# A change to a kernel

A Trainium2 kernel in raw Bass. Each change is traced through the code before it is run; then its result is given, and at the end why.

## The inputs

From the reference program:

~~~python
D_MODEL = 1024
BATCH = 1
SEQ = 512
DEPTH = 1
DEC_BATCH = 1
DEC_SEQ = 32
PAST_LEN = 128
CHUNK = 64
N_HEADS = D_MODEL // 128
HEAD_DIM = 64
V_DIM = 2 * HEAD_DIM
QK_WIDTH = N_HEADS * 2 * HEAD_DIM
V_WIDTH = N_HEADS * V_DIM
ROT_DIM = HEAD_DIM // 4
ROPE_THETA = 500000.0
ATTN_SCALE = HEAD_DIM ** -0.5
Q_BLOCK = 128
POOL_WINDOWS = (2, 4, 8, 16)
N_POOL_GROUPS = 4
POOL_WIDTH = D_MODEL // 2
POOL_GROUP_DIM = POOL_WIDTH // N_POOL_GROUPS
POOL_BUF = max(POOL_WINDOWS) - 1
N_EXPERT_GROUPS = 4
EXPERTS_PER_GROUP = 4
N_EXPERTS = N_EXPERT_GROUPS * EXPERTS_PER_GROUP
EXPERT_TOP_K = 2
EXPERT_HIDDEN = D_MODEL // 2
IN_WIDTH = POOL_WIDTH + 2 * QK_WIDTH + V_WIDTH + 2 * D_MODEL
IN_SPLITS = (POOL_WIDTH, POOL_WIDTH + QK_WIDTH, POOL_WIDTH + 2 * QK_WIDTH, POOL_WIDTH + 2 * QK_WIDTH + V_WIDTH)
RMS_EPS = 1e-6
kernel_name = 'hybrid_pool_diffattn_hiermoe_stream_step'
~~~

The reference program's inputs, by name, type and shape:

~~~text
x_prompt: float32 [1, 512, 1024]
x_sample: float32 [1, 32, 1024]
cache_k: float32 [1, 1, 128, 8, 128]
cache_v: float32 [1, 1, 128, 8, 128]
state_pool: float32 [1, 1, 15, 512]
norm_mix_g: float32 [1, 1024]
w_in: float32 [1, 1024, 5632]
b_gate: float32 [1, 2048]
lambda_q1: float32 [1, 64]
lambda_k1: float32 [1, 64]
lambda_q2: float32 [1, 64]
lambda_k2: float32 [1, 64]
subln_g: float32 [1, 128]
pool_w: float32 [1, 4, 128, 128]
pool_scale: float32 [1, 512]
w_pool_branch: float32 [1, 512, 1024]
w_attn_branch: float32 [1, 1024, 1024]
w_out: float32 [1, 1024, 1024]
norm_ffn_g: float32 [1, 1024]
w_router_group: float32 [1, 1024, 4]
b_router_group: float32 [1, 4]
w_router_expert: float32 [1, 4, 1024, 4]
b_router_expert: float32 [1, 4, 4]
w_expert_gate: float32 [1, 16, 1024, 512]
w_expert_up: float32 [1, 16, 1024, 512]
w_expert_down: float32 [1, 16, 512, 1024]
final_norm_g: float32 [1024]
~~~

## The kernel

This version passes the check below. Parts that the changes do not touch are left out, as marked.

~~~python
import math
from contextlib import ExitStack
import concourse.bass as bass
import numpy as np
from concourse import mybir
F32 = mybir.dt.float32
F32R = mybir.dt.float32r
I32 = mybir.dt.int32
ALU = mybir.AluOpType
ACT = mybir.ActivationFunctionType
AX = mybir.AxisListType
P = 128
D = 1024
KD = D // P
SEQ, DEC, PAST = 512, 32, 128
TOK = SEQ + DEC
HALF = TOK // 2
NT = 5
LAST = P - DEC
HEADS, HD, CHUNK = 8, 64, 64
# ... lines 21 to 24 left out
SCALE = HD ** -0.5
LAM_INIT = 0.8 - 0.6 * math.exp(-0.3 * 0)
ROT, THETA = 16, 500000.0
EXPERTS, EG, EPG, HID = 16, 4, 4, 512
Q0, GATE0 = POOLW, POOLW + 3 * D
NEG = -1e30
# ... lines 31 to 40 left out
RA, S, RM = 4, 4, 24
C_ID, C_COS, C_SIN, C_INV, C_TRI, C_ONE = 0, 128, 288, 448, 508, 636
C_IOTA, C_VAL, C_LIST, C_STEP, C_TILE, C_NONE, C_SLOT, C_W = (
# ... lines 44 to 51 left out
    for col, f in ((C_COS, np.cos), (C_SIN, np.sin)):
# ... lines 53 to 72 left out
def build(nc, a, o):
    base0 = nc.sbuf_base
    base0 = (base0 + 63) // 64 * 64
    K = 1024
# ... lines 77 to 89 left out
    with ExitStack() as ctx:
        sem = lambda n: ctx.enter_context(nc.semaphore(n))
# ... lines 92 to 94 left out
        small = region(52 * K)
        cst = small("cst", [P, C_W])
        bg = small("bg", [P, 16])
        psc = small("psc", [P, NG])
        sbg = small("sbg", [P, 1])
        lamv = at("lamv", 98 * K, [P, 4, HD])
        gk = at("gk", 97 * K, [P, KD])
        lame = small("lame", [P, 2])
        nlam = small("nlam", [P, 1])
# ... lines 104 to 117 stand in the diff
        rb = small("rb", [P, EG + EXPERTS])
        idn = small("idn", [P, 2], I32)
        ydn = at("ydn", 98 * K + 128, [P, 2], I32)
        wgh = at("wgh", 98 * K, [P, NT, 2], F32R)
        wgl = at("wgl", 98 * K + 64, [P, NT, 2])
        over = small("over", [P, 1], I32)
        keep = small("keep", [P, NT])
        kept = small("kept", [P, NT], I32)
        ids = small("ids", [P, 1], I32)
        sum15 = small("sum15", [P, 2])
        root15 = small("root15", [P, 1])
        HR = 58 * K + 64
# ... lines 130 to 136 stand in the diff
        kl = hr("kl", [P, SEQ], F32R)
        kth = hr("kth", [P, 2 * P], F32R)
        ktl = hr("ktl", [P, 2 * P], F32R)
        vv = hr("vv", [P, NT + 1, 2, P], F32R)
        vh, vl = vv[:, :, 0, :], vv[:, :, 1, :]
        ath = hr("ath", [P, 4, P], F32R)
        atl = hr("atl", [P, 4, P], F32R)
        assert hr.pos[0] <= 99 * K, hr.pos[0]
# ... lines 145 to 178 left out
        att = at("att", 99 * K, [P, NT, HEADS, P])
# ... lines 180 to 213 left out
        clamped = at("clamped", 96 * K + 256, [P, NT, P])
# ... lines 215 to 218 left out
        ps = ctx.enter_context(nc.psum_tensor("ps", [P, 8, 512], F32))
# ... lines 220 to 225 left out
        dch, ach = sem("dve_chain"), sem("act_chain")
# ... lines 227 to 234 left out
        tr_mm, tr_hi, tr_lo, sc_mm, nb_done, exp_done, am_done, ta_mm, ath_done, atl_done, av_mm, av_ev = (
            sem(n) for n in ("tr_mm", "tr_hi", "tr_lo", "sc_mm", "nb_done", "exp_done", "am_done", "ta_mm",
                             "ath_done", "atl_done", "av_mm", "av_ev"))
        sq_done, cl_done, an_done, at_mm, at_hi, at_lo = sem("sq_done"), sem("clamp_done"), sem("an_done"), sem("at_mm"), sem("at_hi"), sem("at_lo")
# ... lines 239 to 263 left out
        id_m = cst[:, C_ID:C_ID + P]
        col = lambda t: slice(P * t, P * t + P) if t < 4 else slice(TOK - P, TOK)
# ... lines 266 to 274 left out
        for i in range(4):
# ... lines 276 to 279 left out
            if i == 3:
                jobs.append(("last", 0, []))
# ... lines 282 to 284 left out
        GB0 = H0 + 4 * HEADS
        AB0 = GB0 + 8
        O0 = AB0 + 8
        NCH = O0 + 8
        LAST_ROWS, MAP = (next(j for j, (s, i, _) in enumerate(jobs) if (s, i) == v) for v in (("last", 0), ("pl", 1)))
        act_jobs = [j for j, (s, _, _) in enumerate(jobs) if s != "pA"]
# ... lines 291 to 296 stand in the diff
        LAST_TILE = ORDER[-1]
        HALVES = (slice(0, HD), slice(HD, P))
# ... lines 299 to 305 stand in the diff
                return 512 if n == jobs[MAP][2][0] else SLOT
            return WH if n < GB0 else SLOT
        def later_source(n):
            if n < AB0:
                m, q = divmod(n - GB0, 2)
# ... lines 311 to 337 left out
        def _(sp):
# ... lines 339 to 346 left out
            sp.dma_start(x[0:LAST, 4, :], xp[SEQ - LAST:SEQ]).then_inc(x_in[4], 16)
            sp.dma_start(x[LAST:P, 4, :], xs).then_inc(x_in[4], 16)
# ... lines 349 to 397 left out
            def head_out(g):
                sp.wait_ge(rope_done, g + 1)
                sp.sem_inc(sp_go, 1)
                for j, (dp, ds) in enumerate(((new_k, new_ks), (new_v, new_vs))):
                    c = slice(P * (j + 1), P * (j + 2))
                    sp.dma_start(dp[:, g, :].rearrange("(t p) c -> p t c", p=P), qkv[:, 0:4, c]).then_inc(kv_out, 16)
                    sp.dma_start(ds[:, g, :], qkv[LAST:P, 4, c]).then_inc(kv_out, 16)
# ... lines 405 to 431 left out
            early = [4] + list(range(9, RM - 2))
# ... lines 433 to 466 left out
            with sp.If(more > 0):
                with sp.Fori(0, (ROWS - EXPERTS) // 2) as eh:
                    first = sp.snap((2 * eh) % EXPERTS)
# ... lines 470 to 565 left out
        def _(act):
            def hi(n, w=None):
# ... lines 568 to 582 left out
                nc.scalar.activation(split_slot(n)[0][:, 0:w], rawA[:, n % RA, 0:w], ACT.Copy).then_inc(hi_done, 1)
            split = [0]
            def split_to(n):
                while split[0] <= n:
                    hi(split[0])
                    split[0] += 1
            def root(rows, t, scratch, done, src=x):
                roots[0] += 1
                nc.scalar.activation(scratch, src[rows, t, :], ACT.Square, accum_out=rsx[rows, t:t + 1]).then_inc(ach, 1)
                act.wait_ge(ach, roots[0])
                nc.scalar.activation(rsx[rows, t:t + 1], rsx[rows, t:t + 1], ACT.Sqrt, scale=1.0 / D,
                                     bias=eps[rows]).then_inc(done, 1)
# ... lines 595 to 607 left out
            def rows_hi(t):
# ... lines 609 to 613 left out
                nc.scalar.activation(hTh[:, :, c0:c0 + n0].rearrange("p (b k) n -> p b k n", b=2), v,
                                     ACT.Copy).then_inc(xt_hi, 1)
# ... lines 616 to 624 left out
            nc.scalar.activation(U[:, :, BUF + SEQ:US], ps[:, 6, :].rearrange("p (g n) -> p g n", g=4)[:, :, 0:BUF],
                                 ACT.Copy).then_inc(st_ev, 1)
            act.wait_ge(lam_s, 1)
            nc.scalar.activation(lame[:], lame[:], ACT.Exp).then_inc(lam_e, 1)
            act.wait_ge(w_small, 15 * 16)
            for j, (stage, i, chunks) in enumerate(jobs):
# ... lines 631 to 642 left out
                if stage == "u":
                    early, late = (ps[:, b + 2 * h:b + 2 * h + 2, :] for h in range(2))
# ... lines 645 to 647 left out
                    nc.scalar.activation(U[:, 2 * i:2 * i + 2, US:UW], late[:, :, n1:n1 + DEC], ACT.Copy).then_inc(ws_act, 1)
                elif stage == "gA":
# ... lines 650 to 653 left out
                    if i == 0:
                        act.wait_ge(pool_done, 1)
                        nc.scalar.activation(ddh[:], dd[:], ACT.Copy).then_inc(dh_done, 1)
                elif stage == "last":
                    nc.scalar.activation(pst[96:P, :, :], ps[96:P, b:b + 2, :], ACT.Copy).then_inc(ws_act, 1)
# ... lines 659 to 664 left out
            def hi_head(q, n, rnd, w=WH):
# ... lines 666 to 671 left out
                nc.scalar.activation(wh[:, sl, 0:w], rawA[:, sl, 0:w], ACT.Copy).then_inc(hi_done, 1)
            def evacuate(h, tiles=range(NT)):
                for t in tiles:
# ... lines 675 to 678 left out
                    if t == 0 and not (isinstance(h, int) and h == 0):
                        act.wait_ge(kv_out, 64 * h)
                        act.wait_ge(tr_lo, 2 * h)
                        act.wait_ge(vlo_done, h)
                    nc.scalar.activation(qkv[:, t, :], ps[:, t, 0:384], ACT.Copy).then_inc(acc_ev, 1)
            def square(g, t):
# ... lines 685 to 724 stand in the diff
                nc.scalar.activation(vh[:, NT, :], ckv[:, 1, :], ACT.Copy).then_inc(vhi_done, 1)
                act.wait_ge(tr_mm, 2 * g + 1)
                nc.scalar.activation(qh[:, 0:SEQ], ps[:, 5, :], ACT.Copy)
                nc.scalar.activation(kh[:], ps[:, 6, :], ACT.Copy).then_inc(tr_hi, 1)
                act.wait_ge(tr_mm, 2 * g + 2)
                nc.scalar.activation(qh[:, SEQ:TOK], ps[:, 7, LAST:P], ACT.Copy)
# ... lines 731 to 744 stand in the diff
                else:
                    act.wait_ge(gb_mm, b // 2 + 1)
                nc.scalar.activation(gate[:, b, :].rearrange("p (h n) -> p h n", h=2),
                                     ps[:, 2 * (b % 2):2 * (b % 2) + 2, 0:HALF], ACT.Copy).then_inc(gb_ev, 1)
            act.sem_inc(sq_done, NT)
            split_to(H0 + 5)
            act.wait_ge(out_done, 32)
            evacuate(0)
            def head(h, w_next=WH):
# ... lines 754 to 763 stand in the diff
            head(1)
            with act.Fori(2, HEADS - 1) as h:
                head(h)
# ... lines 767 to 782 stand in the diff
            warm(ACT.Sqrt)
            act.wait_ge(ms_done, 1)
            nc.scalar.activation(rsa[:], rsa[:], ACT.Sqrt, scale=1.0 / P).then_inc(rt_done, 1)
            split_to(AB0 + 1)
            def gate_part(b, h):
# ... lines 788 to 792 left out
                nc.scalar.activation(gate[:, b, tc], ps[:, 2 * (b % 2) + h, 0:tc.stop - tc.start], ACT.Copy).then_inc(gb_ev, 1)
            for b in (6, 7):
                gate_part(b, 0)
            for t in range(NT):
# ... lines 797 to 802 left out
                nc.scalar.activation(hTh[:, :, c0:c0 + n0].rearrange("p (b k) n -> p b k n", b=2), v,
                                     ACT.Copy, scale=sbg[:, 0:1]).then_inc(at_hi, 1)
            split_to(AB0 + 3)
            for c in range(KD):
                if c == 0:
                    act.wait_ge(gb_ev, KD + 2)
                nc.scalar.activation(gate[:, c, :], gate[:, c, :], ACT.Sigmoid, bias=bg[:, KD + c:KD + c + 1]).then_inc(gate_done, 1)
            for m in range(4):
                split_to(AB0 + 2 * m + (4 if m < 3 else 5))
                for b in ((slice(2 * m, 2 * m + 2),) if m < 3 else (slice(6, 7), slice(7, 8))):
                    act.wait_ge(ab_sum, m + 1 if m < 3 else b.stop - 3)
                    nc.scalar.activation(mh[:, b, :], mA[:, b, :], ACT.Copy).then_inc(ab_hi, 1)
            nc.scalar.activation(decm_hi, mA[:, :, SEQ:TOK], ACT.Copy).then_inc(ab_hi, 1)
            split_to(NCH - 1)
            def m_hi_split(n, par, c, rnd, first=False):
# ... lines 818 to 823 left out
                nc.scalar.activation(wh[:, (c + 1) % S, :], rawM[:, slot, :], ACT.Copy).then_inc(m_hi, 1)
            for s in range(2 * NT):
# ... lines 826 to 829 left out
                nc.scalar.activation(rsq[:, 512 * (s % 2):512 * (s % 2) + 512], x[:, t, hs], ACT.Square, scale=D ** -0.5,
                                     accum_out=ssx[:, t, m:m + 1]).then_inc(ach, 1)
# ... lines 832 to 836 left out
                nc.scalar.activation(h2T[:, 4 * (s % 2):4 * (s % 2) + 4, :],
                                     ps[:, 4 + s % 2, :].rearrange("p (k n) -> p k n", k=4), ACT.Copy).then_inc(h2_ev, 1)
                if m:
                    act.wait_ge(ach, roots[0])
                    act.wait_ge(eps_added, 1)
                    nc.scalar.activation(rsx[:, i:i + 1], ssx[:, t, 1:2], ACT.Sqrt, bias=ssx[:, t, 0:1]).then_inc(rt_done, 1)
# ... lines 843 to 846 left out
            nc.scalar.activation(rt[:, 8:13, :], rt[:, 8:13, :], ACT.Exp).then_inc(ge_done, 1)
            warm(ACT.Silu)
            def first_rows_hi():
                for b in range(2):
                    act.wait_ge(xg_mm, b + 1)
                    nc.scalar.activation(xh[:, 4 * b:4 * b + 4, :], ps[:, 2 + b, :].rearrange("p (k n) -> p k n", k=4),
                                         ACT.Copy).then_inc(xg_hi, 1)
            def rows_hi(i, par):
                act.wait_ge(xg_mm, i + 2)
                nc.scalar.activation(xh[:].rearrange("p (b k) n -> p b k n", b=2),
                                     ps[:, 2:4, :].rearrange("p b (k n) -> p b k n", k=4), ACT.Copy).then_inc(xg_hi, 1)
            def item(ip, par, row=None, final=False):
# ... lines 859 to 873 left out
                for half in range(2):
# ... lines 875 to 877 left out
                    nc.scalar.activation(hh[:, 2 * half:2 * half + 2, :],
                                         ps[:, 4, 256 * half:256 * half + 256].rearrange("p (k n) -> p k n", k=2),
                                         ACT.Copy).then_inc(hid_hi, 1)
# ... lines 881 to 890 left out
                for b in range(2):
                    nc.scalar.activation(yb[:, par, 512 * b:512 * b + 512], ps[:, 5 + b, :], ACT.Copy,
                                         scale=lw[:, row]).then_inc(y_ev, 1)
# ... lines 894 to 900 left out
            def finish(ip):
# ... lines 902 to 911 left out
                for b in range(2):
# ... lines 913 to 915 left out
                    nc.scalar.activation(sq15[:, hs], yb[:, 1, hs], ACT.Square, accum_out=sum15[:, b:b + 1]).then_inc(ach, 1)
                act.wait_ge(rs15, 1)
                act.wait_ge(ach, roots[0])
                nc.scalar.activation(root15[:], sum15[:, 1:2], ACT.Sqrt, scale=1.0 / D, bias=sum15[:, 0:1]).then_inc(f_rt, 1)
                act.wait_ge(rs15, 2)
                nc.scalar.activation(yb[:, 0, 0:512], xg[:, 1, 0:512], ACT.Copy, scale=root15[:]).then_inc(y15_done, 1)
# ... lines 922 to 931 left out
        def _(dve):
            V = nc.vector
            links = [0]
            def link(ins, base=0):
# ... lines 936 to 941 stand in the diff
                h, l = split_slot(n)
                V.tensor_tensor(l[:, 0:w], rawA[:, n % RA, 0:w], h[:, 0:w].bitcast(F32),
                                ALU.subtract).then_inc(lo_done, 1)
            split = [0]
            def split_to(n):
                while split[0] <= n:
                    lo(split[0])
                    split[0] += 1
            V.memset(eps[:], EPS).then_inc(eps_done, 1)
            V.memset(U[:, :, 0:BUF], 0.0).then_inc(pad_done, 1)
            V.memset(shift[:, 0:1], math.log(MAP_SCALE))
            V.memset(shift[:, 1:2], 0.0)
# ... lines 954 to 971 left out
            for t in range(NT):
# ... lines 973 to 978 left out
                V.tensor_tensor(ol, v, oh, ALU.subtract).then_inc(xt_lo, 1)
                split_to(FIRST_SPLITS[t])
            dve.wait_ge(w_small, 15 * 16)
            for i in range(2):
                ins = V.scalar_tensor_tensor(out=lamv[:, 2 * i, :], in0=lamv[:, 2 * i, :], scalar=1.0,
                                             in1=lamv[:, 2 * i + 1, :], op0=ALU.mult, op1=ALU.mult,
                                             accum_out=lame[:, i:i + 1])
# ... lines 986 to 989 left out
            V.scalar_tensor_tensor(out=nlam[:], in0=lame[:, 1:2], scalar=-LAM_INIT, in1=lame[:, 0:1],
                                   op0=ALU.add, op1=ALU.subtract).then_inc(lam_done, 1)
# ... lines 992 to 1015 left out
            for j, (stage, i, chunks) in enumerate(jobs):
# ... lines 1017 to 1023 left out
                if (stage, i) == ("gA", 1):
                    dve.wait_ge(dh_done, 1)
                    V.tensor_tensor(ddl[:], dd[:], ddh[:].bitcast(F32), ALU.subtract).then_inc(dl_done, 1)
                if stage == "pl":
                    dve.wait_ge(ws_act, count(act_jobs, j))
                    for c in range(2):
                        g = 2 * i + c
                        ins = V.scalar_tensor_tensor(out=pll[:, g, :].rearrange("p (h n) -> p h n", h=2), in0=acc[:, c],
                                                     scalar=psc[:, g:g + 1],
                                                     in1=plh[:, g, :].bitcast(F32).rearrange("p (h n) -> p h n", h=2),
                                                     op0=ALU.mult, op1=ALU.subtract)
# ... lines 1035 to 1043 left out
                        V.tensor_tensor(mv[:, 1], acc[:, 1], gv[:, 1], ALU.mult).then_inc(ws_dve, 1)
            def lo_head(q, n, w=WH):
                sl = (H0 + q) % S
# ... lines 1047 to 1088 stand in the diff
                                ALU.add).then_inc(dec_done, 1)
            def rope(g, lk):
                v = qkv[:, :, 0:256].rearrange("p t (g d) -> p t g d", g=4)
# ... lines 1092 to 1096 left out
                V.tensor_tensor(tmp[0], x1, cos, ALU.mult)
                V.tensor_tensor(tmp[1], x2, sin, ALU.mult)
                V.tensor_tensor(tmp[2], x2, cos, ALU.mult)
# ... lines 1100 to 1106 stand in the diff
                dve.wait_ge(tr_hi, 2 * g + 1)
                V.tensor_tensor(ql[:, 0:SEQ], ps[:, 5, :], qh[:, 0:SEQ].bitcast(F32), ALU.subtract)
                V.tensor_tensor(kl[:], ps[:, 6, :], kh[:].bitcast(F32), ALU.subtract).then_inc(tr_lo, 1)
                dve.wait_ge(tr_hi, 2 * g + 2)
# ... lines 1111 to 1122 stand in the diff
            d1 = links[0] + per_head - per_tail
            def head(h, w_next=WH):
                n = H0 + 4 * h
                first = isinstance(h, int) and h == 1
                base = 0 if first else d1 + per_head * (h - 2)
# ... lines 1128 to 1137 stand in the diff
                    clamp(h - 2, 0, lk)
                attend(h - 1, lambda k: lo_head(k % 4, n + k, WH if k == 3 else w_next), lk)
                assert links[0] == (d1 if first else per_head)
            head(1)
            with dve.Fori(2, HEADS - 1) as h:
                head(h)
# ... lines 1144 to 1155 stand in the diff
            dve.wait_ge(sq_done, NT * (HEADS + 1))
            link(V.tensor_scalar(rsa[:], ssb[:], full, 1.0 / SQ_SCALE, ALU.min, ALU.mult))
            V.tensor_scalar(fin[:], ssb[:], full, 2.0 ** -20, ALU.is_lt, ALU.mult)
            V.tensor_scalar(rsa[:], rsa[:], P * EPS * SQ_SCALE, None, ALU.add).then_inc(ms_done, 1)
            dve.wait_ge(rt_done, NT + 1)
            link(V.reciprocal(rsa[:], rsa[:]))
            link(V.tensor_tensor(rsa[:], rsa[:], fin[:], ALU.mult))
            def scaled(t):
                V.tensor_tensor(att[:, t], att[:, t], rsa[:, t, :].unsqueeze(2).broadcast_to([P, HEADS, P]),
                                ALU.mult).then_inc(an_done, 1)
            def attention_lo(t):
                dve.wait_ge(at_hi, t + 1)
                v, oh, ol = rows_lo(t, AT_BANKS[t])
                V.scalar_tensor_tensor(out=ol, in0=v, scalar=sbg[:, 0:1], in1=oh, op0=ALU.mult,
                                       op1=ALU.subtract).then_inc(at_lo, 1)
# ... lines 1171 to 1182 left out
            for m in range(4):
# ... lines 1184 to 1198 left out
                V.tensor_tensor(mA[:, 2 * m:2 * m + 2, :], mA[:, 2 * m:2 * m + 2, :], gt[:], ALU.add).then_inc(ab_sum, 1)
                dve.wait_ge(ab_hi, m + 1)
                V.tensor_tensor(ml[:, 2 * m:2 * m + 2, :], mA[:, 2 * m:2 * m + 2, :],
                                mh[:, 2 * m:2 * m + 2, :].bitcast(F32), ALU.subtract).then_inc(ab_lo, 1)
            for c in range(2):
                r = lambda v: v.rearrange("p (h n) -> p h n", h=2)
                link(V.tensor_tensor(r(gt[:, c, :]), ps[:, 4 + 2 * c:6 + 2 * c, 0:HALF], r(gate[:, 6 + c, :]), ALU.mult))
                V.tensor_tensor(mA[:, 6 + c, :], mA[:, 6 + c, :], gt[:, c, :], ALU.add).then_inc(ab_sum, 1)
            for c in range(2):
                dve.wait_ge(ab_hi, 4 + c)
                V.tensor_tensor(ml[:, 6 + c, :], mA[:, 6 + c, :], mh[:, 6 + c, :].bitcast(F32), ALU.subtract).then_inc(ab_lo, 1)
# ... lines 1210 to 1213 left out
            def add_half(s):
# ... lines 1215 to 1217 left out
                if t < 4:
                    V.tensor_tensor(x[:, t, hs], ps[:, s % 4, :], x[:, t, hs], ALU.add).then_inc(o_ev, 1)
                else:
                    link(V.tensor_tensor(x[LAST:P, t, hs], ps[2 * DEC:LAST, s % 4, :], x[LAST:P, t, hs], ALU.add))
                    V.tensor_tensor(x[LAST:P, t, hs], ps[LAST:P, s % 4, :], x[LAST:P, t, hs], ALU.add).then_inc(o_ev, 1)
# ... lines 1223 to 1234 left out
            def m_lo_split(c):
                dve.wait_ge(m_hi, c + 1)
                sl = (c + 1) % S
                V.tensor_tensor(wl[:, sl, :], rawM[:, c, :], wh[:, sl, :].bitcast(F32), ALU.subtract).then_inc(m_lo, 1)
# ... lines 1239 to 1247 left out
            V.tensor_scalar(ssx[:, :, 0], ssx[:, :, 0], EPS, None, ALU.add).then_inc(eps_added, 1)
            dve.wait_ge(gb_in, 32)
            for i in range(NT):
                if i == NT - 1:
                    normal_rows(i - 1)
                    dve.wait_ge(lg_mm, 2 * NT - 1)
                    early = lg[:, 0:NT - 1, :]
# ... lines 1255 to 1285 left out
            V.tensor_tensor(ra[1][:], chosen[:, 0], chosen[:, 1], ALU.add).then_inc(sel_done, 1)
            kt = lambda r, n: r.unsqueeze(3).broadcast_to([P, 2, NT, n])
            row = lambda c, n: cst[:, c:c + n].unsqueeze(1).unsqueeze(1).broadcast_to([P, 2, NT, n])
            values = cst[:, C_LIST:C_LIST + 2 * NT].rearrange("p (k t) -> p k t", k=2)
# ... lines 1290 to 1398 left out
            def finish(ip):
# ... lines 1400 to 1422 left out
                V.reciprocal(root15[:], root15[:]).then_inc(rs15, 1)
# ... lines 1424 to 1437 left out
        def _(pe):
            T = nc.tensor
# ... lines 1440 to 1553 left out
            def project(h, j, after={}):
                n = H0 + 4 * h + j // 2
                sl, k = (H0 + j // 2) % S, j % 2
                if k == 0:
                    pe.wait_ge(lo_done, n + 1)
                wc = slice(384 * k, 384 * k + 384)
                for t in range(NT):
                    if j == 0:
                        pe.wait_ge(acc_ev, NT * (h - 1) + t + 1)
                        if t == 4:
                            pe.wait_ge(dec_done, h)
                    if t < 4:
                        ins = three(ps[:, t, 0:384], hTh[:, j, col(t)], hTl[:, j, col(t)], wh[:, sl, wc], wl[:, sl, wc],
                                    j == 0, j == KD - 1)
                    else:
                        both = dec[:, 2 * DEC * j:2 * DEC * j + P]
                        T.matmul(ps[:, t, 0:384], both, wh[:, sl, wc], start=j == 0, stop=False)
                        ins = T.matmul(ps[:, t, 0:384], both, wl[:, sl, wc], start=False, stop=j == KD - 1)
                    if j == KD - 1 and t < 4:
                        ins.then_inc(acc_mm, 1)
                    if t == NT - 1 and k == 1:
                        ins.then_inc(mm_done, 1)
                    if t in after:
                        after[t]()
# ... lines 1578 to 1629 stand in the diff
            def head(h):
                if isinstance(h, int) and h == 1:
# ... lines 1632 to 1646 stand in the diff
            head(HEADS - 1)
            def gate_block(b, after={}):
                if b < 2:
                    pe.wait_ge(acc_ev, NT * (HEADS - 1) + 2 * b + 2)
                else:
                    pe.wait_ge(gb_ev, b - 1)
                for k in range(KD):
                    n = GB0 + 2 * (b // 2) + k // 4
                    if k % 4 == 0:
                        pe.wait_ge(lo_done, n + 1)
                    c0 = 256 * (k % 4) + P * (b % 2)
                    for h in range(2):
                        tc = slice(HALF * h, HALF * (h + 1))
                        ins = three(ps[:, 2 * (b % 2) + h, 0:HALF], wh[:, n % S, c0:c0 + P], wl[:, n % S, c0:c0 + P],
                                    hTh[:, k, tc], hTl[:, k, tc], k == 0, k == KD - 1)
                    if b % 2 and k == 3:
                        ins.then_inc(mm_done, 1)
                    if k == KD - 1:
# ... lines 1665 to 1691 stand in the diff
                    ins = T.transpose(ps[:, AT_BANKS[t] + k // 4, P * (k % 4):P * (k % 4 + 1)], att[:, t, k, :], id_m)
                ins.then_inc(at_mm, 1)
            def gate_part(b, h, after={}):
# ... lines 1695 to 1697 left out
                for k in range(KD):
                    n = GB0 + 2 * (b // 2) + k // 4
# ... lines 1700 to 1925 left out
~~~

## The check

Each version is built for the chip and then run in the instruction-level simulator with its race detector on. The run must end, and the outputs must be finite and agree with the reference within bounds. A version can fail by a data race, a semaphore race, a deadlock, NaN or inf, wrong values, a read of memory that it has not written, or a refusal by the build. The simulator fills memory that was never written with NaN and refuses most reads of bytes that still belong to an earlier tile. The race detector takes semaphore waits and drains, with what follows from them, as order. Queue order serves between TensorE's matmuls and transposes, except in the row-tile case below; on another engine it does not order a compute instruction's write after an earlier compute instruction's read, whatever the distance. It also counts as data races, when nothing orders them, two engines on one PSUM bank and 32-partition quadrant, reads included; two matmuls from different row tiles of one tiling mode into one bank and quadrant; and two Pool instructions in which different Q7 cores both read or both write the same 16 partitions, the cores being counted from each operand's start partition. A wait on an engine's compute instruction covers its earlier compute instructions. Most reads of SBUF or PSUM bytes last written under another tensor's name are refused, padding included.

## Change 1, to the kernel above

~~~diff
--- before.py
+++ after.py
@@ -104,14 +104,14 @@
         eps = small("eps", [P, 1])
         warmed = small("warmed", [P, 1])
         rsx = small("rsx", [P, NT])
-        mx = small("mx", [P, 2, 2])
-        nb = small("nb", [P, 2, 2])
-        esum = small("esum", [P, 2, 2])
-        rinv = small("rinv", [P, 2, 2])
+        mx = small("mx", [P, 2, 2, 2])
+        nb = small("nb", [P, 2, 2, 2])
+        esum = small("esum", [P, 2, 2, 2])
+        rinv = small("rinv", [P, 2, 2, 2])
         rsa = small("rsa", [P, NT, HEADS])
         ssb = small("ssb", [P, NT, HEADS])
         shift = small("shift", [P, 2])
-        ratio = small("ratio", [P, 2])
+        ratio = small("ratio", [P, 2, 2])
         wgt = small("wgt", [P, NT, 2])
         idi = small("idi", [P, ROWS + 2], I32)
         wr = small("wr", [P, KD, EG + EXPERTS])
@@ -130,7 +130,7 @@
         assert small.pos[0] <= HR, small.pos[0]
         hr = region(HR)
         qkv = hr("qkv", [P, NT, 384])
-        E = [hr("E0", [P, 2, 384]), hr("E1", [P, 2, 512])]
+        E = [hr("E0", [P, 2, 512]), hr("E1", [P, 2, 512])]
         qh = hr("qh", [P, TOK], F32R)
         ql = hr("ql", [P, TOK], F32R)
         kh = hr("kh", [P, SEQ], F32R)
@@ -291,6 +291,11 @@
         dve_jobs = [j for j, (s, _, _) in enumerate(jobs) if s in ("pl", "pA")]
         count = lambda js, j: sum(1 for v in js if v <= j)
         WH = 768
+        GROUPS = ((0, 2), (1, 4), (3,))
+        NGR = len(GROUPS)
+        PLACE = {0: 384, 2: 0, 1: 0, 4: 256, 3: 0}
+        def keys_at(t):
+            return slice(PLACE[t], PLACE[t] + (P * (t + 1) if t < 4 else 2 * P))
         FINAL = (0, 4, 1, 2, 3)
         AT_BANKS = (4, 6, 4, 6, 4)
         TOKEN_PARTS = (slice(0, 2 * P), slice(2 * P, TOK))
@@ -299,7 +304,6 @@
         X_BANKS, FIRST_SPLITS = (4, 0, 6, 2, 4), (-1, 0, 1, 2, 3)
         U_CUT = 2 * P
         U_HALVES = (slice(0, U_CUT), slice(U_CUT, TOK))
-        GATE_BLOCKS = {1: (2,), 3: (3,), 5: (4,)}
         IDLE = (3, 2, 24, 6, 24, 0)
         def words(n):
             if n < H0:
@@ -685,40 +689,34 @@
                 act.wait_ge(cl_done, 2 * g + (1 if t < 3 else 2))
                 nc.scalar.activation(clamped[:, t, :], clamped[:, t, :], ACT.Square, scale=SQ_SCALE,
                                      accum_out=ssb[:, t, bass.ds(g, 1)]).then_inc(sq_done, 1)
-            def step(g, s, split_next=None, early=None):
-                if s < NT and not (isinstance(g, int) and g == 0):
-                    square(g - 1, s)
-                if s >= 2:
-                    act.wait_ge(av_mm, NT * g + s - 1)
-                    act.wait_ge(sq_done, NT * g + s - 1)
-                    nc.scalar.activation(att[:, s - 2, g, :], ps[:, 7, 0:P], ACT.Copy, scale=rinv[:, s % 2, 0:1])
-                    nc.scalar.activation(clamped[:, s - 2, :], ps[:, 7, P:2 * P], ACT.Copy,
-                                         scale=rinv[:, s % 2, 0:1]).then_inc(av_ev, 1)
-                if split_next is not None:
-                    split_next()
-                if early is not None:
-                    early()
-                if 1 <= s <= NT:
-                    kb = s if s < NT else 2
-                    act.wait_ge(ta_mm, NT * g + s)
-                    nc.scalar.activation(ath[:, 0:kb, :], ps[:, 7, 0:kb * P].rearrange("p (k n) -> p k n", k=kb),
-                                         ACT.Copy).then_inc(ath_done, 1)
-                if s < NT:
-                    n = P * (s + 1) if s < 4 else 2 * P
-                    if s >= 2:
-                        act.wait_ge(ta_mm, NT * g + s - 1)
-                    elif not (isinstance(g, int) and g == 0):
-                        act.wait_ge(ta_mm, NT * g)
-                    for m in range(2):
-                        act.wait_ge(nb_done, 2 * NT * g + 2 * s + m + 1)
-                        ins = nc.scalar.activation(E[s % 2][:, m, 0:n], ps[:, 5 + m, 0:n], ACT.Exp,
-                                                   bias=nb[:, s % 2, m:m + 1], scale=SCALE,
-                                                   accum_out=esum[:, s % 2, m:m + 1])
-                    ins.then_inc(exp_done, 1)
-            def attend(g, nxt, gate_blocks={}, early=None, behind=None):
+            def output(g, i):
+                for c, t in enumerate(GROUPS[i]):
+                    if c == 0:
+                        act.wait_ge(av_mm, NGR * g + i + 1)
+                        act.wait_ge(sq_done, NT * g + max(GROUPS[i]) + 1)
+                    scale = rinv[:, i % 2, c, 0:1]
+                    nc.scalar.activation(att[:, t, g, :], ps[:, 7, 2 * P * c:2 * P * c + P], ACT.Copy, scale=scale)
+                    ins = nc.scalar.activation(clamped[:, t, :], ps[:, 7, 2 * P * c + P:2 * P * c + 2 * P], ACT.Copy, scale=scale)
+                ins.then_inc(av_ev, 1)
+            def probs_hi(g, i):
+                act.wait_ge(ta_mm, NGR * g + i + 1)
+                nc.scalar.activation(ath[:], ps[:, 7, :].rearrange("p (k n) -> p k n", k=4), ACT.Copy).then_inc(ath_done, 1)
+            def exponentials(g, i):
+                if i == 2:
+                    act.wait_ge(ta_mm, NGR * g + 1)
+                elif not (isinstance(g, int) and g == 0):
+                    act.wait_ge(ta_mm, NGR * g)
+                for m in range(2):
+                    act.wait_ge(nb_done, 2 * NGR * g + 2 * i + m + 1)
+                    for c, t in enumerate(GROUPS[i]):
+                        ins = nc.scalar.activation(E[i % 2][:, m, keys_at(t)], ps[:, 5 + m, keys_at(t)], ACT.Exp,
+                                                   bias=nb[:, i % 2, m, c:c + 1], scale=SCALE,
+                                                   accum_out=esum[:, i % 2, c, m:m + 1])
+                ins.then_inc(exp_done, 1)
+            def attend(g, nxt, early=None, last=False):
                 act.wait_ge(acc_ev, NT * (g + 1))
                 if not (isinstance(g, int) and g == 0):
-                    act.wait_ge(av_mm, NT * g)
+                    act.wait_ge(av_mm, NGR * g)
                 act.wait_ge(ckv_in, 32 * (g + 1))
                 act.wait_ge(dec_done, g + 1)
                 nc.scalar.activation(vh[:, 0:NT, :], qkv[:, :, 2 * P:3 * P], ACT.Copy)
@@ -731,14 +729,32 @@
                 nc.scalar.activation(kth[:], ps[:, 7, P:3 * P], ACT.Copy).then_inc(tr_hi, 1)
                 nxt(3)
                 nxt(4)
-                for s in range(NT):
-                    for b in gate_blocks.get(s, ()):
-                        gate_block(b)
-                    step(g, s, (lambda: nxt(5)) if s == 2 and not behind else None, early if s == NT - 1 else None)
-                    if behind and s in (2, 3):
-                        nxt(s + 3)
-                for b in gate_blocks.get(NT, ()):
-                    gate_block(b)
+                first = isinstance(g, int) and g == 0
+                if not first:
+                    for t in range(3):
+                        square(g - 1, t)
+                exponentials(g, 0)
+                if last:
+                    gate_block(2)
+                if not first:
+                    for t in range(3, NT):
+                        square(g - 1, t)
+                if not last:
+                    nxt(5)
+                probs_hi(g, 0)
+                exponentials(g, 1)
+                if last:
+                    nxt(5)
+                output(g, 0)
+                if last:
+                    gate_block(3)
+                if early is not None:
+                    early()
+                probs_hi(g, 1)
+                exponentials(g, 2)
+                if last:
+                    nxt(6)
+                    gate_block(4)
             def gate_block(b):
                 if b % 2:
                     act.wait_ge(mm_done, GB0 + b + 1)
@@ -754,10 +770,11 @@
                 n = H0 + 4 * h
                 first = isinstance(h, int) and h == 1
                 if not first:
-                    step(h - 2, NT)
+                    output(h - 2, 1)
+                    probs_hi(h - 2, 2)
                 hi_head(2, n + 2, h)
                 if not first:
-                    step(h - 2, NT + 1)
+                    output(h - 2, 2)
                 attend(h - 1, lambda k: hi_head(k % 4, n + k, h + k // 4, WH if k == 3 else w_next),
                        early=lambda: evacuate(h, (0,)))
                 evacuate(h, range(1, NT))
@@ -767,16 +784,18 @@
             head(HEADS - 1, SLOT)
             act.wait_ge(ws_dve, len(dve_jobs))
             split[0] = GB0 + 2
-            step(HEADS - 2, NT)
+            output(HEADS - 2, 1)
+            probs_hi(HEADS - 2, 2)
             split_to(GB0 + 2)
             gate_block(0)
-            step(HEADS - 2, NT + 1)
+            output(HEADS - 2, 2)
             gate_block(1)
-            attend(HEADS - 1, lambda k: split_to({3: GB0 + 3, 4: GB0 + 5, 5: GB0 + 6, 6: GB0 + 7}[k]), GATE_BLOCKS, behind=True)
-            step(HEADS - 1, NT)
+            attend(HEADS - 1, lambda k: split_to({3: GB0 + 3, 4: GB0 + 5, 5: GB0 + 6, 6: GB0 + 7}[k]), last=True)
+            output(HEADS - 1, 1)
+            probs_hi(HEADS - 1, 2)
             for t in range(3):
                 square(HEADS - 1, t)
-            step(HEADS - 1, NT + 1)
+            output(HEADS - 1, 2)
             gate_block(5)
             for t in range(3, NT):
                 square(HEADS - 1, t)
@@ -936,6 +955,9 @@
                 links[0] += 1
                 ins.then_inc(dch, 1)
                 dve.wait_ge(dch, base + links[0])
+            def mark(ins):
+                links[0] += 1
+                ins.then_inc(dch, 1)
             def lo(n):
                 dve.wait_ge(hi_done, n + 1)
                 w = words(n)
@@ -1047,42 +1069,44 @@
                 dve.wait_ge(hi_done, n + 1)
                 V.tensor_tensor(wl[:, sl, 0:w], rawA[:, sl, 0:w], wh[:, sl, 0:w].bitcast(F32),
                                 ALU.subtract).then_inc(lo_done, 1)
-            per_head = 3 + 5 * NT
+            per_head = 3 + 3 * NT + 2 * NGR
             per_tail = 4
             def clamp(g, part, lk):
                 tiles = slice(0, 3) if part == 0 else slice(3, NT)
-                dve.wait_ge(av_ev, NT * g + (3 if part == 0 else NT))
+                dve.wait_ge(av_ev, NGR * g + (2 if part == 0 else NGR))
                 dve.wait_ge(sq_done, NT * (g + 1))
                 lk(V.tensor_tensor(att[:, tiles, g, :], att[:, tiles, g, :], clamped[:, tiles, :], ALU.add))
                 V.tensor_scalar(clamped[:, tiles, :], att[:, tiles, g, :], CLAMP, -CLAMP, ALU.min,
                                 ALU.max).then_inc(cl_done, 1)
-            def step(g, s, lk, join=None):
-                if 1 <= s <= NT:
-                    t = s - 1
-                    n = P * (t + 1) if t < 4 else 2 * P
-                    dve.wait_ge(exp_done, NT * g + s)
-                    lk(V.reciprocal(rinv[:, t % 2, :], esum[:, t % 2, :]))
-                    a0, a1 = E[t % 2][:, 0, 0:n], E[t % 2][:, 1, 0:n]
-                    lk(V.scalar_tensor_tensor(out=ratio[:, t % 2:t % 2 + 1], in0=esum[:, t % 2, 0:1],
-                                              scalar=rinv[:, t % 2, 1:2], in1=nlam[:], op0=ALU.mult, op1=ALU.mult))
-                    V.scalar_tensor_tensor(out=a0, in0=a1, scalar=ratio[:, t % 2:t % 2 + 1], in1=a0,
-                                           op0=ALU.mult, op1=ALU.add).then_inc(am_done, 1)
-                if join is not None:
-                    join_sample(join)
-                if s < NT:
-                    n = P * (s + 1) if s < 4 else 2 * P
-                    dve.wait_ge(sc_mm, NT * g + s + 1)
-                    unseen = ps[0:HD, 5:7, n - CHUNK:n] if s < 4 else ps[:, 5:7, 0:LAST]
-                    lk(V.memset(unseen, NEG))
-                    for m in range(2):
-                        lk(V.tensor_reduce(mx[:, s % 2, m:m + 1], ps[:, 5 + m, 0:n], AX.X, ALU.max))
-                        V.scalar_tensor_tensor(out=nb[:, s % 2, m:m + 1], in0=mx[:, s % 2, m:m + 1], scalar=-SCALE,
-                                               in1=shift[:, m:m + 1], op0=ALU.mult, op1=ALU.add).then_inc(nb_done, 1)
-                if 1 <= s <= NT:
-                    kb = s if s < NT else 2
-                    dve.wait_ge(ath_done, NT * g + s)
-                    V.tensor_tensor(atl[:, 0:kb, :], ps[:, 7, 0:kb * P].rearrange("p (k n) -> p k n", k=kb),
-                                    ath[:, 0:kb, :].bitcast(F32), ALU.subtract).then_inc(atl_done, 1)
+            def probs(g, i, lk):
+                n = len(GROUPS[i])
+                dve.wait_ge(exp_done, NGR * g + i + 1)
+                lk(V.reciprocal(rinv[:, i % 2, 0:n, :], esum[:, i % 2, 0:n, :]))
+                lk(V.scalar_tensor_tensor(out=ratio[:, i % 2, 0:n], in0=esum[:, i % 2, 0:n, 0], scalar=nlam[:],
+                                          in1=rinv[:, i % 2, 0:n, 1], op0=ALU.mult, op1=ALU.mult))
+                for c, t in enumerate(GROUPS[i]):
+                    a0, a1 = E[i % 2][:, 0, keys_at(t)], E[i % 2][:, 1, keys_at(t)]
+                    ins = V.scalar_tensor_tensor(out=a0, in0=a1, scalar=ratio[:, i % 2, c:c + 1], in1=a0,
+                                                 op0=ALU.mult, op1=ALU.add)
+                ins.then_inc(am_done, 1)
+            def largest(g, i, lk):
+                dve.wait_ge(sc_mm, NGR * g + i + 1)
+                n = len(GROUPS[i])
+                for c, t in enumerate(GROUPS[i]):
+                    r = keys_at(t)
+                    ins = V.memset(ps[0:HD, 5:7, r.stop - CHUNK:r.stop] if t < 4 else ps[:, 5:7, r.start:r.start + LAST], NEG)
+                    (mark if c < n - 1 else lk)(ins)
+                for m in range(2):
+                    for c, t in enumerate(GROUPS[i]):
+                        ins = V.tensor_reduce(mx[:, i % 2, m, c:c + 1], ps[:, 5 + m, keys_at(t)], AX.X, ALU.max)
+                        (mark if c < n - 1 else lk)(ins)
+                    V.scalar_tensor_tensor(out=nb[:, i % 2, m, 0:n], in0=mx[:, i % 2, m, 0:n], scalar=-SCALE,
+                                           in1=shift[:, m:m + 1].broadcast_to([P, n]), op0=ALU.mult,
+                                           op1=ALU.add).then_inc(nb_done, 1)
+            def probs_lo(g, i):
+                dve.wait_ge(ath_done, NGR * g + i + 1)
+                V.tensor_tensor(atl[:], ps[:, 7, :].rearrange("p (k n) -> p k n", k=4), ath[:].bitcast(F32),
+                                ALU.subtract).then_inc(atl_done, 1)
             def join_sample(g):
                 dve.wait_ge(acc_ev, NT * (g + 1))
                 V.tensor_tensor(qkv[LAST:P, 4, :], ps[2 * DEC:LAST, 4, 0:384], qkv[LAST:P, 4, :],
@@ -1100,7 +1124,7 @@
                 lk(V.tensor_tensor(tmp[3], x1, sin, ALU.mult))
                 V.tensor_tensor(x1, tmp[0], tmp[1], ALU.subtract)
                 V.tensor_tensor(x2, tmp[2], tmp[3], ALU.add).then_inc(rope_done, 1)
-            def attend(g, nxt, lk, splits=(1, 2)):
+            def attend(g, nxt, lk, last=False):
                 dve.wait_ge(vhi_done, g + 1)
                 V.tensor_tensor(vl[:, 0:NT, :], qkv[:, :, 2 * P:3 * P], vh[:, 0:NT, :].bitcast(F32), ALU.subtract)
                 V.tensor_tensor(vl[:, NT, :], ckv[:, 1, :], vh[:, NT, :].bitcast(F32), ALU.subtract).then_inc(vlo_done, 1)
@@ -1111,12 +1135,16 @@
                 V.tensor_tensor(ql[:, SEQ:TOK], ps[:, 7, LAST:P], qh[:, SEQ:TOK].bitcast(F32), ALU.subtract)
                 V.tensor_tensor(ktl[:], ps[:, 7, P:3 * P], kth[:].bitcast(F32), ALU.subtract).then_inc(tr_lo, 1)
                 nxt(3)
-                for s in range(NT):
-                    step(g, s, lk)
-                    if s == 0 and not (isinstance(g, int) and g == 0):
-                        clamp(g - 1, 1, lk)
-                    if s in splits:
-                        nxt(s + 3)
+                largest(g, 0, lk)
+                if not (isinstance(g, int) and g == 0):
+                    clamp(g - 1, 1, lk)
+                for i in range(1, NGR):
+                    probs(g, i - 1, lk)
+                    nxt(3 + i + (i - 1) * last)
+                    largest(g, i, lk)
+                    probs_lo(g, i - 1)
+                    if last:
+                        nxt(3 + 2 * i)
             dve.wait_ge(lam_done, 1)
             dve.wait_ge(out_done, 32)
             split_to(H0 + 5)
@@ -1128,10 +1156,11 @@
                 if not first:
                     links[0] = 0
                 lk = lambda ins: link(ins, base)
-                if first:
-                    join_sample(h - 1)
-                else:
-                    step(h - 2, NT, lk, h - 1)
+                if not first:
+                    probs(h - 2, 2, lk)
+                join_sample(h - 1)
+                if not first:
+                    probs_lo(h - 2, 2)
                 rope(h - 1, lk)
                 lo_head(2, n + 2)
                 if not first:
@@ -1144,12 +1173,15 @@
             head(HEADS - 1, SLOT)
             links[0] = d1 + per_head * (HEADS - 2)
             split[0] = GB0 + 2
-            step(HEADS - 2, NT, link, HEADS - 1)
+            probs(HEADS - 2, 2, link)
+            join_sample(HEADS - 1)
+            probs_lo(HEADS - 2, 2)
             rope(HEADS - 1, link)
             split_to(GB0 + 2)
             clamp(HEADS - 2, 0, link)
-            attend(HEADS - 1, lambda k: split_to({3: GB0 + 3, 4: GB0 + 5, 5: GB0 + 6, 6: GB0 + 7}[k]), link, (1, 2, 3))
-            step(HEADS - 1, NT, link)
+            attend(HEADS - 1, lambda k: split_to({3: GB0 + 3, 4: GB0 + 4, 5: GB0 + 5, 6: GB0 + 6, 7: GB0 + 7}[k]), link, True)
+            probs(HEADS - 1, 2, link)
+            probs_lo(HEADS - 1, 2)
             clamp(HEADS - 1, 0, link)
             clamp(HEADS - 1, 1, link)
             full = 2.0 ** 128 * SQ_SCALE ** 2
@@ -1578,52 +1610,46 @@
             def turn(g):
                 pe.wait_ge(rope_done, g + 1)
                 if not (isinstance(g, int) and g == 0):
-                    pe.wait_ge(exp_done, NT * g)
+                    pe.wait_ge(exp_done, NGR * g)
                 for m in range(2):
                     for t in range(4):
                         ins = T.transpose(ps[:, 5 + m, P * t:P * t + P], qkv[:, t, P * m:P * m + P], id_m)
                 ins.then_inc(tr_mm, 1)
                 if not (isinstance(g, int) and g == 0):
-                    pe.wait_ge(av_ev, NT * g)
+                    pe.wait_ge(av_ev, NGR * g)
                 for m in range(2):
                     T.transpose(ps[:, 7, P * m:P * m + P], qkv[:, 4, P * m:P * m + P], id_m)
                 pe.wait_ge(ckv_in, 32 * (g + 1))
                 T.transpose(ps[:, 7, 2 * P:3 * P], ckv[:, 0, :], id_m).then_inc(tr_mm, 1)
-            def scores(g, t):
-                if t == 0:
+            def scores(g, i):
+                if i == 0:
                     pe.wait_ge(tr_lo, 2 * g + 1)
                 else:
-                    if t == 4:
-                        pe.wait_ge(tr_lo, 2 * g + 2)
-                    pe.wait_ge(exp_done, NT * g + t)
-                n = P * (t + 1) if t < 4 else 2 * P
-                for low_q, low_k in ((False, False), (True, False), (False, True)):
-                    for m, r in enumerate(HALVES):
-                        keys = (kl if low_k else kh)[r, 0:n] if t < 4 else (ktl if low_k else kth)[r, :]
-                        ins = T.matmul(ps[:, 5 + m, 0:n], (ql if low_q else qh)[r, col(t)], keys,
-                                       start=not (low_q or low_k), stop=low_k)
+                    pe.wait_ge(tr_lo, 2 * g + 2)
+                    pe.wait_ge(exp_done, NGR * g + i)
+                for t in GROUPS[i]:
+                    for low_q, low_k in ((False, False), (True, False), (False, True)):
+                        for m, r in enumerate(HALVES):
+                            keys = (kl if low_k else kh)[r, 0:P * (t + 1)] if t < 4 else (ktl if low_k else kth)[r, :]
+                            ins = T.matmul(ps[:, 5 + m, keys_at(t)], (ql if low_q else qh)[r, col(t)], keys,
+                                           start=not (low_q or low_k), stop=low_k)
                 ins.then_inc(sc_mm, 1)
-            def turn_probs(g, t):
-                pe.wait_ge(am_done, NT * g + t + 1)
-                if t:
-                    pe.wait_ge(av_ev, NT * g + t)
-                for kb in range(t + 1 if t < 4 else 2):
-                    ins = T.transpose(ps[:, 7, P * kb:P * kb + P], E[t % 2][:, 0, P * kb:P * kb + P], id_m)
+            def turn_probs(g, i):
+                pe.wait_ge(am_done, NGR * g + i + 1)
+                if i:
+                    pe.wait_ge(av_ev, NGR * g + i)
+                for k in range(4):
+                    ins = T.transpose(ps[:, 7, P * k:P * k + P], E[i % 2][:, 0, P * k:P * k + P], id_m)
                 ins.then_inc(ta_mm, 1)
-            def values(g, t):
-                pe.wait_ge(atl_done, NT * g + t + 1)
-                vs = range(t + 1) if t < 4 else (4, NT)
-                for kb, v in enumerate(vs):
-                    T.matmul(ps[:, 7, 0:2 * P], ath[:, kb, :], vv[:, v], start=kb == 0, stop=False)
-                    ins = T.matmul(ps[:, 7, 0:P], atl[:, kb, :], vv[:, v, 0, :], start=False, stop=kb == len(vs) - 1)
+            def values(g, i):
+                pe.wait_ge(atl_done, NGR * g + i + 1)
+                for c, t in enumerate(GROUPS[i]):
+                    vs = range(t + 1) if t < 4 else (4, NT)
+                    k0, o0 = PLACE[t] // P, 2 * P * c
+                    for kb, v in enumerate(vs):
+                        T.matmul(ps[:, 7, o0:o0 + 2 * P], ath[:, k0 + kb, :], vv[:, v], start=kb == 0, stop=False)
+                        ins = T.matmul(ps[:, 7, o0:o0 + P], atl[:, k0 + kb, :], vv[:, v, 0, :], start=False, stop=kb == len(vs) - 1)
                 ins.then_inc(av_mm, 1)
-            def attend_step(g, s):
-                if s >= 2:
-                    values(g, s - 2)
-                if s < NT:
-                    scores(g, s)
-                if 1 <= s <= NT:
-                    turn_probs(g, s - 1)
             project_first()
             for j in range(2, KD):
                 project(0, j)
@@ -1632,15 +1658,16 @@
                     project(h, 0)
                     project(h, 1)
                 else:
-                    project(h, 0, {0: lambda: values(h - 2, 3), NT - 1: lambda: turn_probs(h - 2, 4)})
-                    project(h, 1, {3: lambda: values(h - 2, 4)})
+                    project(h, 0, {0: lambda: values(h - 2, 1), NT - 1: lambda: turn_probs(h - 2, 2)})
+                    project(h, 1, {3: lambda: values(h - 2, 2)})
                 turn(h - 1)
                 project(h, 2)
-                for s in range(NT):
-                    if s >= 2:
-                        values(h - 1, s - 2)
-                    scores(h - 1, s)
-                    project(h, s + 3, {1: lambda: turn_probs(h - 1, s - 1)} if s else {})
+                scores(h - 1, 0)
+                project(h, 3)
+                project(h, 4, {3: lambda: scores(h - 1, 1)})
+                project(h, 5, {1: lambda: turn_probs(h - 1, 0)})
+                project(h, 6, {0: lambda: values(h - 1, 0), 3: lambda: scores(h - 1, 2)})
+                project(h, 7, {1: lambda: turn_probs(h - 1, 1)})
             head(1)
             with pe.Fori(2, HEADS - 1) as h:
                 head(h)
@@ -1665,27 +1692,22 @@
                         ins.then_inc(mm_done if b % 2 else gb_mm, 1)
                     if k in after:
                         after[k]()
-            gate_block(0, {3: lambda: values(HEADS - 2, 3), KD - 1: lambda: turn_probs(HEADS - 2, 4)})
-            gate_block(1, {5: lambda: values(HEADS - 2, 4)})
-            turn(HEADS - 1)
             last = HEADS - 1
-            def values_scores(s):
-                values(last, s - 2)
-                scores(last, s)
-            gate_block(2, {3: lambda: scores(last, 0), 7: lambda: scores(last, 1)})
-            gate_block(3, {1: lambda: turn_probs(last, 0), 3: lambda: values_scores(2),
-                           5: lambda: turn_probs(last, 1), 7: lambda: values_scores(3)})
-            gate_block(4, {1: lambda: turn_probs(last, 2), 3: lambda: values_scores(4),
-                           5: lambda: turn_probs(last, 3), 7: lambda: values(last, 3)})
-            gate_block(5, {1: lambda: turn_probs(last, 4), 4: lambda: values(last, 4)})
+            gate_block(0, {3: lambda: values(last - 1, 1), KD - 1: lambda: turn_probs(last - 1, 2)})
+            gate_block(1, {5: lambda: values(last - 1, 2)})
+            turn(last)
+            gate_block(2, {3: lambda: scores(last, 0)})
+            gate_block(3, {2: lambda: scores(last, 1), 3: lambda: turn_probs(last, 0), 7: lambda: values(last, 0)})
+            gate_block(4, {2: lambda: scores(last, 2), 4: lambda: turn_probs(last, 1), 6: lambda: values(last, 1)})
+            gate_block(5, {1: lambda: turn_probs(last, 2), 4: lambda: values(last, 2)})
             def turn_attention(t):
                 pe.wait_ge(an_done, t + 1)
                 if t == 0:
                     pe.wait_ge(acc_ev, NT * HEADS)
                     pe.wait_ge(dec_done, HEADS)
-                    pe.wait_ge(exp_done, NT * HEADS)
+                    pe.wait_ge(exp_done, NGR * HEADS)
                 elif t == 1:
-                    pe.wait_ge(av_ev, NT * HEADS)
+                    pe.wait_ge(av_ev, NGR * HEADS)
                 else:
                     pe.wait_ge(at_lo, t - 1)
                 for k in range(KD):
~~~

### Trace

1. Hunks in order.
 - mx, nb, esum, rinv and ratio gain a tile axis of 2.
 - E0 widens from 384 to 512.
 - GROUPS ((0,2),(1,4),(3,)), NGR=3, PLACE and keys_at are new; GATE_BLOCKS goes.
 - ACT: step becomes output, probs_hi and exponentials, with a new attend order. Head and tail call these.
 - DVE: mark, probs, largest and probs_lo; per_head, clamp counts and `nxt` indices change.
 - PE: turn, scores, turn_probs and values count by group. Placement in project and gate_block moves, as do the final counts.
 - Memory touched: banks 5, 6, 7; E, ath, atl; exp_done, am_done, ta_mm, ath_done, atl_done, av_mm, av_ev, sc_mm, nb_done, dch.

2. Space. hr from 58K+64 = 59456: qkv 7680, E 8192, qh+ql 4352, kh+kl 4096, kth+ktl 2048, vv 6144, ath+atl 4096 = 36608, ending at 96064. The assert's limit is 99K = 101376, and the printed neighbours gk (97K) and clamped (96K+256 = 98560) lie above. Overlays in lines 145 to 213 are left out. small grows 72 bytes before any padding; C_W and ROWS are left out, so its total cannot be formed.

3. Placement. Group 0: t=2 at 0:384, t=0 at 384:512. Group 1: t=1 at 0:256, t=4 at 256:512. Group 2: t=3 at 0:512. Does any group leave a column of E unwritten, now that turn_probs always reads four blocks? No, each covers 512 exactly, so E, bank 7 and ath are full. `k0 = PLACE[t] // P` gives 3, 0, 0, 2, 0, matching the blocks.

4. Bits of has_written. In scores, t=0 runs its three products per bank before t=2's start clears bank 5+m. The PSUM page of the Trainium skill says first_mm clears bits over the bank, not data, so a finished t=0 survives. values does the same: c=0 ends in 0:256 before c=1 starts in 256:512. Could row tiles collide? Half 0 always writes bank 5 and half 1 bank 6.

5. Masks. t<4: `r.stop - CHUNK:r.stop` on partitions 0:64; t=0 gives 448:512, t=2 gives 320:384. t=4: 256:352, the old 0:96 shifted. Only one half of the memsets is linked, but `mark` also counts, so the wait in `link` needs both. The reductions likewise: mark on c=0, lk on c=1, then the nb instruction reads mx.

6. Chain counts. largest makes 3n links, 15 over 5 tiles; probs 2 each, 6; rope 1, clamps 2: 24 = 3+15+6. In head 1: rope 1, largest 6+6+3, probs 4 = 20 = 24 − per_tail 4. `links[0] == d1` holds. At the tail, heads 2..7 are six, d1 + 24·6, matching HEADS-2.

7. Arithmetic. ratio = (esum0·nlam)·rinv1, the old product in another order. Operands: esum[:, slot, 0:n, 0] and rinv[..., 1] are [P,n], nlam is [P,1], and shift is broadcast to [P,n]. All are in SBUF, start at partition 0 and have legal types. E0 + ratio·E1, scaled by rinv0 in output, is the same attention.

8. Reuse of slot 0 by group 2. E0 and esum: exponentials(g,2) waits ta_mm 3g+1, which follows am_done 3g+1 and so the DVE reads. nb and mx: largest(g,2) comes after probs(g,1)'s wait on exp_done 3g+2, past group 0's exponentials. Could probs(g,2) overwrite rinv slot 0 while output(g,0) reads it? It waits exp_done 3g+3, and output(g,0) stands before exponentials(g,2) on ACT; a wait covers earlier instructions. Across heads, exponentials(g,0) waits ta_mm 3g, which covers both E buffers. output(g-1,2) precedes exponentials(g,0), so probs(g,0) is ordered after it.

9. ath and atl. probs_hi(g,1) follows output(g,0), which waited av_mm 3g+1; probs_hi(g,2) follows output(g,1), with 3g+2; probs_hi(g+1,0) follows output(g,2). So PE's reads are over. DVE's atl write waits ath_done, which carries the same order.

10. Bank 7. turn waits av_ev 3g. turn_probs(g,0) has no av_ev wait; is the turned tail still being read? scores(g,1), earlier on PE, waited tr_lo 2g+2, after both readers. values waits atl_done, which follows ath_done, so ACT and DVE have read. turn_probs(g,i) waits av_ev 3g+i. Banks 5 and 6: scores(g,i) waits exp_done 3g+i for i > 0; DVE reduces bank 6 while ACT reads bank 5 only.

11. clamped. output's sq_done: group 0 needs 5g+3, groups 1 and 2 need 5g+5 and 5g+4. For g=0 the five initial increments serve; later all five squares of g-1 are issued before output(g,0). clamp part 0 waits av_ev 3g+2, covering tiles 0, 2, 1, 4; it needs 0..2. Part 1 waits 3g+3, which adds tile 3.

12. Deadlock in a middle head, h=3, g=2.
 - PE: scores0 (tr_lo), project 3, project 4, scores1 (exp_done 7), project 5 with turn_probs0 (am_done 7).
 - ACT: squares 0..2 need clamp part 0, which DVE does before attend; exponentials0; squares 3,4 need clamp part 1, which follows largest0; hi of n+5 needs project 3, already issued; probs_hi0 follows turn_probs0.
 - DVE: probs0, lo n+4 (hi done at nxt(4)), largest1 (scores1), probs_lo0.
 - PE: project 6 values0, scores2 (exp_done 8); project 7 tile 0 feeds ACT's early evacuate, then turn_probs1 (am_done 8, av_ev 7), which output0 meets before that evacuate.
 - Next head: values(·,1) after t=0 lets output1 run; turn_probs2 after t=4 needs dec_done, which join_sample gives before probs_lo. No cycle.

13. The last head. Does the reordered weight splitting close a cycle?
 - ACT nxt(4) writes GB0+4 and +5, freed by block 1.
 - ACT gate_block(2) waits gb_mm 2; block 2 needs lo of GB0+3, which DVE does before largest0.
 - Block 3: scores1 at k=2, turn_probs0 at k=3, values0 at k=7. ACT's hi of GB0+6 needs mm_done at block 3, k=3, which comes before any wait on it.
 - DVE nxt indices 4, 5, 6, 7 ask for GB0+4..7. nxt(5) gives GB0+5, wanted at block 4 k=4. nxt(6) needs hi of GB0+6, which ACT issues before output0.
 - ACT gate_block(3) needs block 3; then probs_hi1 needs turn_probs1 at block 4 k=4, whose av_ev 22 came earlier. gate_block(4) follows exponentials2.
 - Block 5 waits gb_ev 4, given by blocks 0..3; turn_probs2 at k=1 needs output(7,1), after gate_block(4). output(7,2) follows squares 0..2, which need clamp(7,0), after probs_lo(7,2). values2 is at k=4. All met.

14. The end. turn_attention: t=0 uses banks 4 and 5, with exp_done 24; t=1 uses 6 and 7, with av_ev 24. A use of GATE_BLOCKS in left-out lines cannot be seen; both printed uses are gone.

15. Weighing. No fault was found in the printed lines. The riskiest new access is probs(g,2) writing rinv slot 0 while output(g,0) scales by it; `dve.wait_ge(exp_done, NGR * g + i + 1)` closes it, with ACT's order output before exponentials(g,2). What remains is unseen overlays above the enlarged hr region and small's limit. The forecast is a pass.

Verdict before the run: it passes the check (chance of passing: 87 in 100).

### Result

The version passed the check. It also gave the right result on a Trainium2 chip.

## Why change 1 passed

A near version failed with a data race:

~~~text
PsumBankConflict: PSUM bank conflict (core 0): Activation READ(ps) and the earlier DVE READ(ps) both use PSUM bank 5, partitions 0-31, and nothing orders them: the earlier instruction is DVE instruction #100 and engine Activation is only synchronized with DVE instructions through #99.
Prior Instruction I-2831 : DVE TensorReduce out=[dt.float32@mx_63_set+2:[[8, 128], [1, 2]]] in=[dt.float32@ps_set+2560:[[4096, 128], [512, 2], [1, 384]]] op=AluOpType.max axis=AxisListType.X  update:S[dve_chain]++1
[cut]
~~~

From that version to this one (the hunks that bear on the fault; 2 others are left out):

~~~diff
--- before.py
+++ after.py
@@ -707,9 +707,9 @@
                 elif not (isinstance(g, int) and g == 0):
                     act.wait_ge(ta_mm, NGR * g)
-                for c, t in enumerate(GROUPS[i]):
-                    act.wait_ge(nb_done, NT * g + 2 * i + c + 1)
-                    for m in range(2):
+                for m in range(2):
+                    act.wait_ge(nb_done, 2 * NGR * g + 2 * i + m + 1)
+                    for c, t in enumerate(GROUPS[i]):
                         ins = nc.scalar.activation(E[i % 2][:, m, keys_at(t)], ps[:, 5 + m, keys_at(t)], ACT.Exp,
-                                                   bias=nb[:, i % 2, c, m:m + 1], scale=SCALE,
+                                                   bias=nb[:, i % 2, m, c:c + 1], scale=SCALE,
                                                    accum_out=esum[:, i % 2, c, m:m + 1])
                 ins.then_inc(exp_done, 1)
@@ -1089,11 +1092,16 @@
             def largest(g, i, lk):
                 dve.wait_ge(sc_mm, NGR * g + i + 1)
-                for t in GROUPS[i]:
+                n = len(GROUPS[i])
+                for c, t in enumerate(GROUPS[i]):
                     r = keys_at(t)
-                    lk(V.memset(ps[0:HD, 5:7, r.stop - CHUNK:r.stop] if t < 4 else ps[:, 5:7, r.start:r.start + LAST], NEG))
-                for c, t in enumerate(GROUPS[i]):
-                    lk(V.tensor_reduce(mx[:, i % 2, c, :], ps[:, 5:7, keys_at(t)], AX.X, ALU.max))
-                    V.scalar_tensor_tensor(out=nb[:, i % 2, c, :], in0=mx[:, i % 2, c, :], scalar=-SCALE, in1=shift[:],
-                                           op0=ALU.mult, op1=ALU.add).then_inc(nb_done, 1)
+                    ins = V.memset(ps[0:HD, 5:7, r.stop - CHUNK:r.stop] if t < 4 else ps[:, 5:7, r.start:r.start + LAST], NEG)
+                    (mark if c < n - 1 else lk)(ins)
+                for m in range(2):
+                    for c, t in enumerate(GROUPS[i]):
+                        ins = V.tensor_reduce(mx[:, i % 2, m, c:c + 1], ps[:, 5 + m, keys_at(t)], AX.X, ALU.max)
+                        (mark if c < n - 1 else lk)(ins)
+                    V.scalar_tensor_tensor(out=nb[:, i % 2, m, 0:n], in0=mx[:, i % 2, m, 0:n], scalar=-SCALE,
+                                           in1=shift[:, m:m + 1].broadcast_to([P, n]), op0=ALU.mult,
+                                           op1=ALU.add).then_inc(nb_done, 1)
             def probs_lo(g, i):
                 dve.wait_ge(ath_done, NGR * g + i + 1)
~~~

The tightest place is banks 5 and 6 between the maxima and the exponentials. The PSUM page says two engines may not use one bank and 32-partition quadrant at once, reads included, and it measured ScalarE reads against VectorE reads as colliding.

Here `largest` runs with `for m in range(2):` outermost. For a two-tile group both reductions of bank 5 are counted, and `lk` on the second waits for both, before the `nb` instruction of m=0 increments `nb_done`. ACT's `act.wait_ge(nb_done, 2 * NGR * g + 2 * i + m + 1)` therefore admits bank 5 once DVE has finished with it. DVE then reduces only bank 6, and ACT enters that bank after the second increment. DVE's next use of either bank, in the next `largest` or, after group 2, in later code such as the next head's `ql` and `kl` subtractions, comes after `exp_done`.

The near version reduced `ps[:, 5:7, keys_at(t)]` tile by tile and released ACT after each tile. Its message shows DVE #100 writing `mx` at offset 2 from 384 columns of two banks starting at bank 5, which is t=2 at c=1. ACT was synchronized only through #99, likely the `nb` instruction of t=0, so the ACT read is likely t=0's exponential. Disjoint columns did not help.

The trace in hindsight. The forecast was right. Step 10 decided it: "DVE reduces bank 6 while ACT reads bank 5 only." It quoted no line for this, and step 15 ranked the `rinv` reuse as riskier.

One step has false words. Step 5 says "Only one half of the memsets is linked"; per head there are five memsets, of which two are marked and three linked, since group 2 has one tile and it goes through `lk`. The reductions split 4 marked and 6 linked, so "mark on c=0" fails for group 2 too. The count of 15 links stands.

The pass settles, for this build, the overlays behind step 2 and the unseen uses of `GATE_BLOCKS` in step 14, both of which rested on left-out lines.

To carry over. When several tiles are packed into one PSUM bank and one engine is released tile by tile, check that the releasing engine has finished every read of that bank, not just of that tile's columns.
